# A change to a kernel

A Trainium2 kernel in raw Bass. Each change is traced through the code before it is run; then its result is given, and at the end why.

## The inputs

From the reference program:

~~~python
D_MODEL = 1024
BATCH = 1
SEQ = 512
DEPTH = 1
DEC_BATCH = 8
DEC_SEQ = 4
PAST_LEN = 2048
PAGE_SIZE = 128
MLA_HEADS = 8
Q_LORA = 384
KV_LORA = 256
NOPE_DIM = 128
ROPE_DIM = 64
V_DIM = 128
ROPE_THETA = 10000.0
Q_BLOCK = 128
SSM_HEADS = 32
SSM_HEAD_DIM = 64
D_INNER = SSM_HEADS * SSM_HEAD_DIM
SSM_GROUPS = 4
HEADS_PER_GROUP = SSM_HEADS // SSM_GROUPS
D_STATE = 128
CONV_W = 4
CONV_DIM = D_INNER + 2 * SSM_GROUPS * D_STATE
SSD_BLOCK = 128
N_MEM = 256
MEM_HEADS = 4
MEM_HEAD_DIM = 256
MEM_WIDTH = MEM_HEADS * MEM_HEAD_DIM
D_FF = 4 * D_MODEL
N_BRANCH = 3
ALPHA = (2 * DEPTH) ** 0.25
BETA = (8 * DEPTH) ** -0.25
LN_EPS = 1e-5
RMS_EPS = 1e-6
IN_SIZES = (Q_LORA, KV_LORA, ROPE_DIM, D_INNER, CONV_DIM, SSM_HEADS, MEM_WIDTH, N_BRANCH * D_MODEL)
D_IN = Q_LORA + KV_LORA + ROPE_DIM + D_INNER + CONV_DIM + SSM_HEADS + MEM_WIDTH + N_BRANCH * D_MODEL
kernel_name = "hybrid_mla_ssd_mem_decoder_step"
F32 = jnp.float32
~~~

The reference program's inputs, by name, type and shape:

~~~text
x_prompt: float32 [1, 512, 1024]
x_sample: float32 [8, 4, 1024]
mem_prompt: float32 [1, 256, 1024]
cache_ckv: float32 [160, 128, 256]
cache_krope: float32 [160, 128, 64]
page_table: int32 [8, 16]
cache_mem_k: float32 [8, 256, 4, 256]
cache_mem_v: float32 [8, 256, 4, 256]
state_ssm: float32 [8, 32, 64, 128]
state_conv: float32 [8, 3, 3072]
w_in: float32 [1024, 9952]
q_norm_g: float32 [384]
w_uq: float32 [384, 8, 192]
kv_norm_g: float32 [256]
w_uk: float32 [256, 8, 128]
w_uv: float32 [256, 8, 128]
conv_w: float32 [4, 3072]
conv_b: float32 [3072]
dt_bias: float32 [32]
a_log: float32 [32]
d_skip: float32 [32]
ssm_norm_g: float32 [2048]
w_mem_k: float32 [1024, 4, 256]
w_mem_v: float32 [1024, 4, 256]
b_gate: float32 [3072]
w_o_mla: float32 [1024, 1024]
w_o_ssm: float32 [2048, 1024]
w_o_mem: float32 [1024, 1024]
w_out: float32 [1024, 1024]
ln1_g: float32 [1024]
ln1_b: float32 [1024]
w_up: float32 [1024, 4096]
b_up: float32 [4096]
w_down: float32 [4096, 1024]
b_down: float32 [1024]
ln2_g: float32 [1024]
ln2_b: float32 [1024]
~~~

## The kernel

This version passes the check below. Parts that the changes do not touch are left out, as marked.

~~~python
import numpy as np
from contextlib import ExitStack
P = 128
D_MODEL, SEQ, DEC_BATCH, DEC_SEQ = 1024, 512, 8, 4
PAGE, N_PAGES, N_POOL = 128, 16, 160
MLA_HEADS, Q_LORA, KV_LORA, NOPE, ROPE, V_DIM = 8, 384, 256, 128, 64, 128
SSM_HEADS, HEAD_DIM, GROUPS, D_STATE, CONV_W = 32, 64, 4, 128, 4
D_INNER = SSM_HEADS * HEAD_DIM
CONV_DIM = D_INNER + 2 * GROUPS * D_STATE
N_MEM, MEM_HEADS, MEM_DIM = 256, 4, 256
D_FF = 4 * D_MODEL
ALPHA = 2 ** 0.25
LN_EPS, RMS_EPS = 1e-5, 1e-6
THETA = 10000.0
NS = DEC_BATCH * DEC_SEQ
NS3 = 3 * NS
T = SEQ + NS
HT = T // 2
KC = D_MODEL // P
NB = SEQ // P
HG = SSM_HEADS // GROUPS
# ... lines 22 to 24 left out
NC = CONV_DIM // P
# ... lines 26 to 30 left out
FC = D_FF // P
RING = 4
BLOCK = 1024
# ... lines 34 to 45 left out
_V = {}
# ... lines 47 to 51 left out
        _V[name] = (at, n)
        at += n
    return at
VW = _vec_layout()
def constants():
# ... lines 57 to 80 left out
    half = ROPE // 2
    pos = np.concatenate([np.arange(SEQ), np.tile(N_PAGES * PAGE + np.arange(DEC_SEQ), DEC_BATCH)])
    inv = (np.float32(THETA) ** (-np.arange(half, dtype=np.float32) / half)).astype(np.float32)
# ... lines 84 to 94 left out
    def __init__(self, sem, start=0):
        self.sem, self.k = sem, start
    def next(self, n=1):
        self.k += n
        return self.k
# ... lines 100 to 106 left out
PHASES = [("dt", 1, 1), ("conv", 1, QC), ("ssm", GROUPS, GC + QC), ("mem_k", KC, 1), ("heads", MLA_HEADS, 5),
# ... lines 108 to 115 left out
MERGE_SPLIT = 2 * (KC - 1)
# ... lines 117 to 127 left out
CREDIT = {"acc0_free": 1, "acc1_free": 1, "blocks_begun": 8, "keys_used": 4,
# ... lines 129 to 156 left out
def program(nc, stream, x_t, mem_t, const, vec, conv_state, ssm_state, pages, ckv_rows, page_cols,
# ... lines 158 to 160 left out
    F, R, I32 = mybir.dt.float32, mybir.dt.float32r, mybir.dt.int32
    ACT, ALU, AX = mybir.ActivationFunctionType, mybir.AluOpType, mybir.AxisListType
    MUL, ADD, SUB, MAX, MIN = ALU.mult, ALU.add, ALU.subtract, ALU.max, ALU.min
    with ExitStack() as ctx:
        def sb(name, cols, dt=F, rows=P):
            return ctx.enter_context(nc.sbuf_tensor(name, [rows, cols], dt))
# ... lines 167 to 172 left out
        vecs = sb("vecs", VW)
        with ExitStack() as whole_x:
            xt = whole_x.enter_context(nc.sbuf_tensor("xt", [P, KC * T], F))
# ... lines 176 to 183 left out
        with ExitStack() as until_merged:
            def early(name, cols):
                return until_merged.enter_context(nc.sbuf_tensor(name, [P, cols], F))
# ... lines 187 to 190 left out
        with ExitStack() as for_merge:
            for_merge.enter_context(nc.sbuf_tensor("under_low", [P, (D_INNER // P + KC) * T + M_LOW_AT], F))
            m_low = for_merge.enter_context(nc.sbuf_tensor("m_low", [P, KC * T], R))
        ROUNDED_AT, ROUNDED = 18016, 6320
        with ExitStack() as rounded_work:
            rounded_work.enter_context(nc.sbuf_tensor("under_rounded", [P, (D_INNER // P + KC) * T + ROUNDED_AT], F))
            rounded = rounded_work.enter_context(nc.sbuf_tensor("rounded", [P, ROUNDED], R))
        with ExitStack() as high_parts:
            high_parts.enter_context(nc.sbuf_tensor("under_work", [P, (D_INNER // P + KC) * T], F))
# ... lines 200 to 202 left out
        f_parts = sb("f_parts", 2 * FC // 2 * T + 4 * BLOCK, R)
# ... lines 204 to 208 left out
        def V(name, j=0):
            at, n = _V[name]
            return vecs[:, at + j:at + j + 1]
        def chunks(tensor, n):
            return tensor[:, 0:n * T].rearrange("p (c t) -> p c t", t=T)
        X, BR, AT = chunks(xt, KC), chunks(branch, D_INNER // P), chunks(attended, KC)
# ... lines 215 to 222 left out
        sem = {name: ctx.enter_context(nc.semaphore(name)) for name in SEMAPHORES}
# ... lines 224 to 227 left out
            def next(self, name, n=1):
                return self.of[name].next(n)
            def value(self, name):
                return self.of[name].value()
            def skip(self, name, n=1):
                self.of[name].next(n)
# ... lines 234 to 382 left out
        assert k.at <= after_heads
# ... lines 384 to 386 left out
        M_SCALE = MEM_DIM ** -0.5
        assert mv_at <= M_LOW_AT and M_LOW_AT + KC * T <= mv_at + 2 * 1024 + (NB + 1) * GW
        X0_AT = 2752
        assert N_MEM <= X0_AT and X0_AT + 2 * KC * T <= after_heads
        X0_H, X0_L = (f_parts[:, X0_AT + i * KC * T:X0_AT + (i + 1) * KC * T].rearrange("p (c t) -> p c t", t=T)
# ... lines 392 to 395 left out
        k = Carver(f_parts, 2 * FC // 2 * T + 4 * BLOCK)
        HALF_F = FC // 2
        hid_h, hid_l = (k(HALF_F * T).rearrange("p (c t) -> p c t", t=T) for _ in range(2))
# ... lines 399 to 416 stand in the diff
        k = Carver()
        k.at = mv_at + 2 * 1024
        assert k.at >= 2 * HALF_F * T + 4 * BLOCK
        mean, inv, neg_mean, mean_sq, x_sum, sq_part = (k(T) for _ in range(6))
        shifted = [a[:, i, 0:HT] for a, i in ((acc[0], 0), (acc[0], 1), (acc[1], 0))]
        shifted += [bank[0][:, 0:HT], bank[2][:, 0:HT], acc[1][:, 1, 0:HT], bank[1][:, 0:HT], bank[3][:, 0:HT]]
        halves = [slice(0, HT), slice(HT, T)]
        out_sq, down_sq = chunks(work, KC), BR[:, 0:KC, :]
        N_SPLIT = [t * per for name, t, per in PHASES if name in ("out", "up0", "down0", "up1", "down1")]
        block = ctx.enter_context(nc.Block())
        @block.gpsimd
        def _(pool):
            pool.memset(mark[0:1, 0:1], 0.0).then_inc(sem["acc0_free"], CREDIT["acc0_free"])
            pool.memset(act_mark[0:1, 0:1], 0.0).then_inc(sem["acc1_free"], CREDIT["acc1_free"])
            for i, name in enumerate(("blocks_begun", "keys_used", "rows_used", "split_begun")):
                pool.memset(grant[0:1, i:i + 1], 0.0).then_inc(sem[name], CREDIT[name])
            t = Counts(pool, {})
            for g in range(GROUPS):
# ... lines 435 to 459 left out
                pool.tensor_tensor(zc[0], zc[0], zc[1], ADD).then_inc(sem["pool_step"], 1)
                pool.wait_ge(sem["sq_ready"], t.next("sq_ready", 2))
                pool.tensor_tensor(zc[2], zc[2], zc[3], ADD).then_inc(sem["pool_step"], 1)
# ... lines 463 to 465 left out
                pool.tensor_tensor(sq_sum, zc[0], zc[2], ADD).then_inc(sem["sq_added"], 1)
# ... lines 467 to 488 left out
            def split_block(i):
                s, (hi, lo) = (SPLIT_FROM + i) % RING, split_of(i)
                pool.wait_ge(sem["hi_ready"], t.next("hi_ready"))
                pool.tensor_tensor(lo, ring[:, s * BLOCK:(s + 1) * BLOCK], hi.bitcast(F),
                        SUB).then_inc(sem["split_ready"], 1)
                pool.wait_ge(sem["split_ready"], t.next("split_ready"))
            pool.wait_ge(sem["mem_used"], 2 * DEC_BATCH)
# ... lines 496 to 506 stand in the diff
        def _(sp):
            block_at = Count(None)
            def load(n=1):
                for _ in range(n):
# ... lines 511 to 514 left out
                    elif at == SPLIT_FROM + RING - 1:
                        sp.wait_ge(sem["split_begun"], CREDIT["split_begun"] + 1)
                    elif at >= RING:
                        sp.wait_ge(sem["blocks_begun"], CREDIT["blocks_begun"] + at - RING + 2)
                    sp.dma_start(ring[:, s * BLOCK:(s + 1) * BLOCK],
# ... lines 520 to 537 left out
            for c in range(0, KC, 2):
                sp.dma_start(X[:, c, :], x_t[:, c, :]).then_inc(sem[f"x{c // 2}_loaded"], 16)
# ... lines 540 to 556 left out
            def begun_behind(at):
                sp.wait_ge(sem["blocks_begun"], CREDIT["blocks_begun"] + at + 2)
# ... lines 559 to 562 left out
            def cached_rows(b):
                if b:
                    sp.wait_ge(sem["rows_used"], CREDIT["rows_used"] + 4 * b - 2)
# ... lines 566 to 581 left out
            def cached_mem(n):
                i = n % 4
                if n == 0:
                    sp.wait_ge(sem["keys_used"], CREDIT["keys_used"] + 4 * DEC_BATCH)
                elif n == 1:
                    begun_behind(SPLIT_AT[AT_SPLIT - 1] + 1)
                elif n < 4:
                    sp.wait_ge(sem["rows_used"], CREDIT["rows_used"] + 4 * DEC_BATCH)
# ... lines 590 to 594 left out
            sp.wait_ge(sem["keys_used"], CREDIT["keys_used"] + 4 * DEC_BATCH)
            sp.wait_ge(sem["stored"], 4 * 16)
            sp.dma_start(mk, o["mem_k"]).then_inc(sem["mem_loaded"], 16)
            def load_x(*cs):
                for c in cs:
                    sp.dma_start(X[:, c, :], x_t[:, c, :]).then_inc(sem["x0_loaded"], 16)
# ... lines 601 to 624 left out
            for half, of in enumerate(halves):
                for c in range(KC):
                    sp.wait_ge(sem["biased"], half * KC + c + 1)
                    sp.dma_start(o["y"][:, c, of], X[:, c, of]).then_inc(sem["stored"], 16)
        @block.scalar
        def _(act):
            t = Counts(act, {"acc0_free": 1, "acc1_free": 1})
            for c in range(1, KC, 2):
                act.dma_start(X[:, c, :], x_t[:, c, :]).then_inc(sem[f"x{c // 2}_loaded"], 16)
            act.dma_start(vecs[:, :], vec).then_inc(sem["const_loaded"], 16)
# ... lines 635 to 638 left out
            def root(a):
# ... lines 640 to 642 left out
                act.activation(a, a, ACT.Exp, scale=-0.5).then_inc(sem["rstd_ready"], 1)
                t.skip("rstd_ready")
            def squares(n_sq, *parts):
                for c, of in parts:
                    act.wait_ge(sem["centred"], t.next("centred"))
                    act.activation(n_sq[:, c, of], X[:, c, of], ACT.Square).then_inc(sem["squared"], 1)
            def mean_square(half):
                of = halves[half]
                act.wait_ge(sem["norm_summed"], t.next("norm_summed"))
                act.activation(mean_sq[:, of], bank[half][:, 0:HT], ACT.Square,
                        scale=1.0 / D_MODEL).then_inc(sem["mean_sq_ready"], 1)
            def inverse_of_half(half):
                of = halves[half]
                act.wait_ge(sem["var_ready"], t.next("var_ready"))
                act.activation(inv[:, of], inv[:, of], ACT.Ln, bias=C("eps")).then_inc(sem["act_step"], 1)
# ... lines 658 to 675 stand in the diff
                last = i - (3 if i < GROUP_SPLIT else 2)
                if last >= 0:
                    act.wait_ge(sem["blocks_begun"], CREDIT["blocks_begun"] + SPLIT_AT[last] + 2)
                act.wait_ge(sem[f"weights_in_slot{s}"], 16 * loaded_before(at + 1, s))
                act.activation(w_high_of(i), ring[:, s * BLOCK:(s + 1) * BLOCK], ACT.Copy).then_inc(sem["hi_ready"], 1)
                t.skip("hi_ready")
            def round_chunks(high_parts, whole, cs):
                for c in cs:
                    act.activation(high_parts[c], whole[:, c, :], ACT.Copy).then_inc(sem["rounded"], 1)
            def split_block(i):
# ... lines 686 to 692 stand in the diff
                act.wait_ge(sem["hi_ready"], t.next("hi_ready"))
            t.skip("acc0_ready"), t.skip("acc0_free")
            act.wait_ge(sem["dt_v"], t.next("dt_v"))
            act.activation(dtw["u"], dtw["abs"], ACT.Exp, scale=-1.0).then_inc(sem["dt_u"], 1)
            act.wait_ge(sem["dt_u"], t.next("dt_u"))
            act.activation(na[:, 0:1], V("alog")[0:SSM_HEADS], ACT.Exp).then_inc(sem["dt_u"], 1)
# ... lines 699 to 751 left out
            for g in range(GROUPS):
                def z_read(hp):
# ... lines 754 to 760 left out
                    act.activation(v2(zth[j]), accv(a), ACT.Tanh, scale=0.5).then_inc(sem[f"acc{a}_free"], 1)
                    t.skip(f"acc{a}_free")
                def group_root():
# ... lines 764 to 766 left out
                    act.activation(rstd, rstd, ACT.Exp, scale=-0.5).then_inc(sem["g_rstd_ready"], 1)
                def decays(h):
# ... lines 769 to 772 left out
                    for c in range(NB):
                        act.activation(toks(d, c), toks(r, c), ACT.Relu, scale=-1.0,
                                bias=cum_tm[:, c, g * HG + h:g * HG + h + 1]).then_inc(sem["act_step"], 1)
                    act.wait_ge(sem["act_step"], t.next("act_step", NB))
                    act.activation(d, d, ACT.Exp, scale=-1.0).then_inc(sem["decay_exp"], 1)
# ... lines 778 to 899 left out
            def read_gate(branch_i, j):
                act.wait_ge(sem["acc0_ready"], t.next("acc0_ready"))
                act.wait_ge(sem["acc1_free"], t.value("acc1_free"))
                act.activation(v2(gate), accv(0), ACT.Tanh, scale=0.5, bias=bias_of(branch_i, j)).then_inc(sem["acc0_free"], 1)
# ... lines 904 to 927 left out
            def cached_rows(b):
                if b:
                    act.wait_ge(sem["rows_used"], CREDIT["rows_used"] + 4 * b)
# ... lines 931 to 939 left out
            for b in range(DEC_BATCH):
# ... lines 941 to 952 left out
                act.activation(s_w, s_diff, ACT.Exp, scale=A_SCALE).then_inc(sem["s_w_ready"], 1)
# ... lines 954 to 956 left out
                act.activation(v2(gates[:, b, :]), accv(1), ACT.Tanh, scale=0.5,
                        bias=bias_of(0, b)).then_inc(sem["acc1_free"], 1)
# ... lines 959 to 967 left out
            for h in range(MEM_HEADS):
                for qb in range(NB):
                    act.wait_ge(sem["max_ready"], t.next("max_ready"))
                    act.activation(m_prob[qb], bank[qb // 2][:, qb % 2 * N_MEM:(qb % 2 + 1) * N_MEM], ACT.Exp,
                            scale=M_SCALE, bias=m_stats[qb][:, 1:2],
# ... lines 973 to 994 left out
            for c in range(KC):
                act.activation(X0_H[:, c, :], X[:, c, :], ACT.Copy).then_inc(sem["rounded"], 1)
# ... lines 997 to 1002 left out
            for c in range(KC):
                act.activation(M_L[:, c, :], BR[:, c, :], ACT.Copy).then_inc(sem["rounded"], 1)
            t.skip("rounded", 2 * KC)
            split_block(1)
            act.wait_ge(sem["acc1_ready"], t.value("acc1_ready"))
            for c in range(KC):
                act.wait_ge(sem["low_even"], t.next("low_even", 4 * KC + 1 if c == 0 else 1))
                act.activation(M_H[:, c, :], BR[:, c, :], ACT.Copy).then_inc(sem["high_ready"], 1)
            for j in range(1, KC):
                read_gate(2, j)
                split_block(2 * j)
                if j < KC - 1:
                    split_block(2 * j + 1)
# ... lines 1016 to 1018 left out
            for i in range(1, 6):
                split_block(MERGE_SPLIT + i)
            squares(out_sq, *((c, whole) for c in range(3)))
# ... lines 1022 to 1038 stand in the diff
            squares(down_sq, *((c, whole) for c in range(3)))
            for c in range(3, KC - 1):
                if c > 3:
                    squares(down_sq, (c - 1, whole))
                split_block(last + 2 * c + 2)
                split_block(last + 2 * c + 3)
            squares(down_sq, (KC - 2, whole), (7, halves[0]))
# ... lines 1046 to 1054 stand in the diff
            t = Counts(dve, {"acc0_free": 1, "acc1_free": 1})
            dve.wait_ge(sem["const_loaded"], 2 * 16)
            dve.wait_ge(sem["state_and_ids_loaded"], 2 * 16)
            dve.wait_ge(sem["acc0_free"], 1)
            def maxima(pairs, scale, signal):
                for scores, stats in pairs:
                    m = dve.reduce_max(stats[:, 0:1], scores, AX.X)
                m.then_inc(sem["dve_step"], 1)
                dve.wait_ge(sem["dve_step"], t.next("dve_step"))
                for _, stats in pairs:
                    dve.tensor_scalar(stats[:, 1:2], stats[:, 0:1], -scale, None, MUL).then_inc(sem[signal], 1)
            def weights(p, stats, exped, signal):
                dve.wait_ge(sem[exped], t.next(exped))
                dve.reciprocal(stats[:, 3:4], stats[:, 2:3]).then_inc(sem["dve_step"], 1)
                dve.wait_ge(sem["dve_step"], t.next("dve_step"))
                dve.tensor_scalar(p, p, stats[:, 3:4], None, MUL).then_inc(sem[signal], 1)
            def sums(n_sq, prepare, add):
                for c in range(3):
# ... lines 1073 to 1076 left out
                    if c == 1:
                        dve.tensor_tensor(x_sum, X[:, 0, :], X[:, 1, :], ADD).then_inc(sem["partly_summed"], 1)
# ... lines 1079 to 1084 left out
                for c in range(3):
                    dve.tensor_tensor(X[:, c, :], X[:, c, :], mean, SUB).then_inc(sem["centred"], 1)
                t.skip("centred", 3)
                prepare(3).then_inc(sem["dve_step"], 1)
                dve.wait_ge(sem["dve_step"], t.next("dve_step"))
                for c in range(3, KC - 1):
                    p = c % 2
                    dve.wait_ge(sem[f"acc{p}_ready"], t.next(f"acc{p}_ready"))
                    dve.tensor_tensor(v2(X[:, c, :]), v2(X[:, c, :]), accv(p), ADD).then_inc(sem["centred"], 1)
# ... lines 1094 to 1096 left out
                    dve.tensor_tensor(x_sum, X[:, 2, :] if c == 3 else x_sum, X[:, c, :],
                            ADD).then_inc(sem["dve_step"], 1)
                    dve.wait_ge(sem["dve_step"], t.next("dve_step"))
                    for j in range(1, 4) if c == 3 else (c,):
                        dve.wait_ge(sem["squared"], t.next("squared", 2 if j == 1 else 1))
                        dve.tensor_tensor(sq_part, n_sq[:, 0, :] if j == 1 else sq_part, n_sq[:, j, :],
                                ADD).then_inc(sem["partly_summed" if j == KC - 2 else "dve_step"], 1)
                        if j < KC - 2:
                            dve.wait_ge(sem["dve_step"], t.next("dve_step"))
                t.skip("partly_summed")
            def add_last(half):
                x7, ready = X[:, KC - 1, halves[half]], "acc1_ready" if half else "half_ready"
                dve.wait_ge(sem[ready], t.next(ready))
                dve.tensor_tensor(x7, x7, acc[1][:, half, 0:HT], ADD).then_inc(sem["centred"], 1)
                t.skip("centred"), t.skip("squared")
            def stats_of_half(half):
                of = halves[half]
                dve.wait_ge(sem["mean_sq_ready"], t.next("mean_sq_ready"))
                t.skip("norm_summed")
                dve.scalar_tensor_tensor(out=inv[:, of], in0=bank[2 + half][:, 0:HT], scalar=1.0 / D_MODEL,
                        in1=mean_sq[:, of], op0=MUL, op1=SUB).then_inc(sem["var_ready"], 1)
                t.skip("var_ready")
                dve.tensor_scalar(neg_mean[:, of], bank[half][:, 0:HT], -1.0 / D_MODEL, None,
                        MUL).then_inc(sem["neg_mean_ready"], 1)
                dve.wait_ge(sem["neg_mean_ready"], t.next("neg_mean_ready"))
# ... lines 1122 to 1127 stand in the diff
                stats_of_half(0)
                recentre(0, 0)
                add_last(1)
                dve.wait_ge(sem["centred"], t.value("centred"))
                dve.tensor_copy(mark[0:1, 0:1], mark[0:1, 0:1]).then_inc(sem["acc1_free"], 1)
                t.skip("acc1_free")
                recentre(1, 0)
                dve.wait_ge(sem["rstd_ready"], t.next("rstd_ready"))
                for n, (c, half) in enumerate(items):
                    if n + 2 < len(items):
# ... lines 1138 to 1171 stand in the diff
                    ADD).then_inc(sem["acc0_free"], 1)
            dve.wait_ge(sem["acc0_free"], t.next("acc0_free"))
            dve.scalar_tensor_tensor(out=w["abs"], in0=w["v"], scalar=-1.0, in1=w["v"], op0=MUL,
                    op1=MAX).then_inc(sem["dt_v"], 1)
            dve.wait_ge(sem["dt_v"], t.next("dt_v"))
            dve.wait_ge(sem["dt_u"], t.next("dt_u", 2))
            dve.tensor_scalar(w["w"], w["u"], 1.0, None, ADD).then_inc(sem["dt_v"], 1)
            dve.wait_ge(sem["dt_v"], t.next("dt_v"))
            dve.tensor_scalar(w["d"], w["w"], -1.0, None, ADD).then_inc(sem["dve_step"], 1)
            dve.wait_ge(sem["dve_step"], t.next("dve_step"))
            dve.tensor_scalar(w["e"], w["d"], 0.0, None, ALU.is_equal).then_inc(sem["dve_step"], 1)
            dve.wait_ge(sem["dve_step"], t.next("dve_step"))
            dve.tensor_tensor(w["d"], w["d"], w["e"], ADD).then_inc(sem["dve_step"], 1)
            dve.wait_ge(sem["dve_step"], t.next("dve_step"))
            dve.reciprocal(w["r"], w["d"]).then_inc(sem["dve_step"], 1)
            dve.wait_ge(sem["dve_step"], t.next("dve_step"))
            dve.tensor_tensor(w["r"], w["r"], w["u"], MUL).then_inc(sem["dve_step"], 1)
            dve.wait_ge(sem["dve_step"], t.next("dve_step"))
            dve.wait_ge(sem["dt_u"], t.next("dt_u"))
            dve.tensor_tensor(w["ln"], w["ln"], w["e"], ADD).then_inc(sem["dve_step"], 1)
            dve.wait_ge(sem["dve_step"], t.next("dve_step"))
            dve.tensor_tensor(w["r"], w["r"], w["ln"], MUL).then_inc(sem["dve_step"], 1)
            dve.wait_ge(sem["dve_step"], t.next("dve_step"))
            dve.tensor_scalar(w["dt"], w["v"], 0.0, None, MAX).then_inc(sem["dve_step"], 1)
            dve.wait_ge(sem["dve_step"], t.next("dve_step"))
            dve.tensor_tensor(w["dt"], w["dt"], w["r"], ADD).then_inc(sem["dve_step"], 1)
            dve.wait_ge(sem["dve_step"], t.next("dve_step"))
            dve.tensor_scalar(na[:, 1:2], na[:, 0:1], -1.0, None, MUL).then_inc(sem["dve_step"], 1)
            dve.wait_ge(sem["dve_step"], t.next("dve_step"))
            dve.tensor_scalar(w["dta"], w["dt"], na[:, 1:2], None, MUL).then_inc(sem["dve_step"], 1)
            dve.wait_ge(sem["dve_step"], t.next("dve_step"))
            dve.tensor_tensor_scan(w["cum"], C("scanmask")[0:SSM_HEADS, :], w["dta"], 0.0, MUL,
                    ADD).then_inc(sem["dve_step"], 1)
            dve.wait_ge(sem["dve_step"], t.next("dve_step"))
            dve.tensor_copy(w["e"][:, 0:P].rearrange("h (o t) -> h o t", t=NS), w["cum"][:, SEQ:T].rearrange(
# ... lines 1207 to 1212 stand in the diff
            for j in range(2):
                dve.memset(ext[j][:, 0:3], 0.0)
            dve.wait_ge(sem["dve_step"], t.next("dve_step"))
            dve.wait_ge(sem["state_and_ids_loaded"], 2 * 16)
            def conv(g, q, between=None):
# ... lines 1218 to 1222 left out
                        DEC_SEQ:EXT_S], 1.0, None, MUL).then_inc(sem["dve_step"], 1)
                dve.wait_ge(sem["dve_step"], t.next("dve_step"))
                tap = lambda i: vecs[:, w0 + ch * CONV_W + i:w0 + ch * CONV_W + i + 1]
                c = cacc[j][:, 0:CL]
                dve.tensor_scalar(c, ext[j][:, 0:CL], tap(0), V("convb", ch), MUL, ADD).then_inc(sem["dve_step"], 1)
                dve.wait_ge(sem["dve_step"], t.next("dve_step"))
                for i in range(1, CONV_W):
# ... lines 1230 to 1232 left out
                    dve.scalar_tensor_tensor(out=c, in0=ext[j][:, i:i + CL], scalar=tap(i), in1=c, op0=MUL,
                            op1=ADD).then_inc(sem[signal], 1)
                    dve.wait_ge(sem[signal], t.next(signal))
            def finish(g, q):
# ... lines 1237 to 1241 left out
                dve.scalar_tensor_tensor(out=out[:, SEQ:T].rearrange("p (b t) -> p b t", t=DEC_SEQ), in0=new(th[j]),
                        scalar=1.0, in1=new(cacc[j]), op0=ADD, op1=MUL).then_inc(sem["conv_ready"], 1)
# ... lines 1244 to 1252 left out
                        NB * SSM_HEADS:(NB + 1) * SSM_HEADS]).then_inc(sem["dve_step"], 1)
            dve.wait_ge(sem["dve_step"], t.next("dve_step", 2))
# ... lines 1255 to 1262 left out
            dve.tensor_tensor(wb_tm[0:NS3, NB, :], bank[3][0:NS3, 0:SSM_HEADS], cum_tm[0:NS3, NB, :],
                    SUB).then_inc(sem["cum_ready"], 1)
# ... lines 1265 to 1269 left out
                    MUL).then_inc(sem["dve_step"], 1)
            dve.wait_ge(sem["dve_step"], t.next("dve_step"))
            conv(0, 4)
            finish(0, 3)
            def rest_of_chunks(low, whole, high_parts, cs):
                for c in cs:
                    dve.wait_ge(sem["rounded"], t.next("rounded"))
                    dve.tensor_tensor(low[c], whole[:, c, :], high_parts[c].bitcast(F), SUB).then_inc(sem["low_even"], 1)
            def rest_of_head_block(i):
# ... lines 1279 to 1281 left out
                dve.tensor_tensor(ring_parts[:, of], ring[:, of], w_high_of(i).bitcast(F), SUB).then_inc(sem["split_ready"], 1)
# ... lines 1283 to 1296 left out
            for g in range(GROUPS):
# ... lines 1298 to 1313 left out
                def turned_samples():
# ... lines 1315 to 1322 left out
                    dve.tensor_tensor(xw_s[NS:2 * NS, :], xw_full, xw_s[NS:2 * NS, :].bitcast(F),
                            SUB).then_inc(sem["xw_s_ready"], 1)
# ... lines 1325 to 1349 left out
                dve.tensor_tensor(dec_new, dec_new, cum_tm[0:NS, NB, g * HG:(g + 1) * HG].rearrange("p (h o) -> p h o",
                        o=1).broadcast_to([NS, HG, NS]), SUB).then_inc(sem["dve_step"], 1)
                dve.wait_ge(sem["dve_step"], t.next("dve_step"))
# ... lines 1353 to 1363 left out
                                P), MUL).then_inc(sem["dve_step"], 1)
                        dve.wait_ge(sem["dve_step"], t.next("dve_step"))
# ... lines 1366 to 1512 left out
                            1.0, None, MUL).then_inc(sem["dve_step"], 1)
                    dve.wait_ge(sem["dve_step"], t.next("dve_step"))
# ... lines 1515 to 1529 left out
                    m.then_inc(sem["dve_step"], 1)
                    dve.wait_ge(sem["dve_step"], t.next("dve_step"))
# ... lines 1532 to 1541 left out
                    dve.memset(q_rot_b, 0.0).then_inc(sem["dve_step"], 1)
                    dve.wait_ge(sem["dve_step"], t.next("dve_step"))
# ... lines 1544 to 1558 left out
                dve.wait_ge(sem["dve_step"], t.next("dve_step"))
                dve.reduce_max(s_stat[:, 0:1], bank[0][:, :], AX.X).then_inc(sem["dve_step"], 1)
                dve.wait_ge(sem["dve_step"], t.next("dve_step"))
                dve.reduce_max(s_stat[0:NS, 1:2], s_new, AX.X).then_inc(sem["dve_step"], 1)
                dve.wait_ge(sem["dve_step"], t.next("dve_step"))
                dve.tensor_tensor(s_stat[0:NS, 0:1], s_stat[0:NS, 0:1], s_stat[0:NS, 1:2],
                        MAX).then_inc(sem["dve_step"], 1)
                dve.wait_ge(sem["dve_step"], t.next("dve_step"))
# ... lines 1567 to 1580 left out
                dve.reduce_max(s_top, over(bank[1][0:1, 2 * NS:2 * NS + P]), AX.X).then_inc(sem["dve_step"], 1)
                dve.wait_ge(sem["dve_step"], t.next("dve_step"))
# ... lines 1583 to 1586 left out
                dve.tensor_tensor(s_coef, s_w, bank[1][0:1, 2 * NS + P:2 * NS + 2 * P], MUL).then_inc(sem["dve_step"], 1)
                dve.wait_ge(sem["dve_step"], t.next("dve_step"))
                dve.reduce_sum(s_total, over(s_coef), AX.X).then_inc(sem["dve_step"], 1)
                dve.wait_ge(sem["dve_step"], t.next("dve_step"))
                dve.reciprocal(s_total, s_total).then_inc(sem["dve_step"], 1)
                dve.wait_ge(sem["dve_step"], t.next("dve_step"))
# ... lines 1593 to 1597 left out
                dve.tensor_copy(s_stat[:, 5:6], bank[1][:, 2 * NS + 2 * P:2 * NS + 2 * P + 1]).then_inc(sem["dve_step"], 1)
                dve.wait_ge(sem["dve_step"], t.next("dve_step"))
# ... lines 1600 to 1628 left out
                dve.tensor_tensor(MG[:, j, :], MG[:, j, :], product, ADD).then_inc(sem["dve_step"], 1)
                dve.wait_ge(sem["dve_step"], t.next("dve_step"))
# ... lines 1631 to 1661 left out
                dve.wait_ge(sem["rounded"], t.next("rounded"))
                dve.tensor_tensor(X0_L[:, c, :], X[:, c, :], X0_H[:, c, :].bitcast(F), SUB).then_inc(sem["low_even"], 1)
# ... lines 1664 to 1669 left out
                dve.wait_ge(sem["rounded"], t.next("rounded"))
                dve.tensor_tensor(M_L[:, c, :], BR[:, c, :], M_L[:, c, :].bitcast(F), SUB).then_inc(sem["low_even"], 1)
            for j in range(KC):
# ... lines 1673 to 1679 left out
                dve.tensor_tensor(m, m, product, ADD).then_inc(sem["dve_step"], 1)
                dve.wait_ge(sem["dve_step"], t.next("dve_step"))
                dve.tensor_scalar(hi, m, 0.5, None, MUL).then_inc(sem["dve_step"], 1)
                dve.wait_ge(sem["dve_step"], t.next("dve_step"))
                dve.scalar_tensor_tensor(out=MG_L[:, j, :], in0=m, scalar=0.5, in1=hi.bitcast(F), op0=MUL,
                        op1=SUB).then_inc(sem["mg_ready"], 1)
# ... lines 1686 to 1698 left out
            for half in range(2):
                for i in range(HALF_F // 4):
                    for p in range(4):
# ... lines 1702 to 1704 left out
                        dve.tensor_scalar(v2(r), accv(p % 2), b, 0.0, ADD, MAX).then_inc(sem[f"acc{p % 2}_free"], 1)
                        dve.wait_ge(sem[f"acc{p % 2}_free"], t.next(f"acc{p % 2}_free"))
                        dve.tensor_tensor(q, r, r, MUL).then_inc(sem["dve_step"], 1)
                        dve.wait_ge(sem["dve_step"], t.next("dve_step"))
                        hi, lo = (a[:, bass.ds(4 * i + p, 1), :].rearrange("p o t -> p (o t)") for a in (hid_h,
                                hid_l))
                        dve.tensor_scalar(hi, q, 1.0, None, MUL).then_inc(sem["dve_step"], 1)
                        dve.wait_ge(sem["dve_step"], t.next("dve_step"))
                        dve.tensor_tensor(lo, q, hi.bitcast(F), SUB).then_inc(sem["hidden_ready"], 1)
# ... lines 1714 to 1717 left out
                for c in range(KC):
                    x = X[:, c, :]
                    dve.tensor_scalar(x, x, ALPHA, V("bdown", c), MUL, ADD).then_inc(sem["dve_step"], 1)
                    dve.wait_ge(sem["dve_step"], t.next("dve_step"))
# ... lines 1722 to 1726 left out
        def _(pe):
# ... lines 1728 to 1733 left out
            def project(p, x, n_blocks=1, width=HT, between=None, read=None):
                pe.wait_ge(sem[f"acc{p}_free"], t.next(f"acc{p}_free"))
                for b in range(n_blocks):
                    w = next_block()
                    for half in range(2):
                        if half and between:
                            between()
                        for k in range(KC):
                            kk = b * KC + k
# ... lines 1743 to 1791 left out
            def sums_of_half(n_sq, half):
                of = halves[half]
                if half == 0:
                    pe.wait_ge(sem["centred"], t.next("centred", 7))
                    t.skip("squared", 7)
                pe.wait_ge(sem["centred"], t.next("centred"))
                pe.matmul(bank[half][:, 0:HT], C("ones"), X[:, KC - 1, of], start=False, stop=True)
                pe.wait_ge(sem["squared"], t.next("squared"))
                m = pe.matmul(bank[2 + half][:, 0:HT], C("ones"), n_sq[:, KC - 1, of], start=False, stop=True)
                m.then_inc(sem["norm_summed"], 1)
            def part_and_first_sums(n_sq):
                part_sums()
                sums_of_half(n_sq, 0)
            def recentre_last_half():
                of = halves[1]
                def chunk(c):
                    pe.matmul(shifted[c], C("ident"), X[:, c, of], start=True, stop=False)
                def less_mean(c):
                    pe.matmul(shifted[c], C("ident"), neg_mean[:, of], start=False, stop=True).then_inc(sem["shifted"], 1)
# ... lines 1811 to 1820 stand in the diff
                        chunk(c)
                    less_mean(c)
            def products(acc_half, wh, wl, xh, xl, k, kk, last, of):
                for n, (w, x) in enumerate(((wh, xh), (wh, xl), (wl, xh))):
                    m = pe.matmul(acc_half, w[:, k * P:(k + 1) * P], x[:, kk, of], start=kk == 0 and n == 0,
                                  stop=kk == last and n == 2)
                    if n == 0:
                        first = m
                return first, m
            def project_parts(p, xh, xl, n_blocks=1, chunk_ready=None, between=None):
                pe.wait_ge(sem[f"acc{p}_free"], t.next(f"acc{p}_free"))
                for b in range(n_blocks):
# ... lines 1833 to 1838 stand in the diff
                                pe.wait_ge(sem[chunk_ready], t.next(chunk_ready))
# ... lines 1840 to 1847 stand in the diff
            def project_last_chunk_last(xh, xl):
                pair = [split_of(splits.next() - 1) for _ in range(2)]
                for p in range(2):
                    pe.wait_ge(sem[f"acc{p}_free"], t.next(f"acc{p}_free"))
                    pe.wait_ge(sem["split_ready"], t.next("split_ready"))
                    for half, of in enumerate(halves):
                        for k in range(KC - 1):
                            if p == 0 and half == 0:
                                pe.wait_ge(sem["mg_ready"], t.next("mg_ready"))
                            first, m = products(acc[p][:, half, 0:HT], *pair[p], xh, xl, k, k, KC - 1, of)
                            if (p, half, k) == (0, 0, 0):
                                first.then_inc(sem["split_begun"], 1)
                pe.wait_ge(sem["mg_ready"], t.next("mg_ready"))
                for p in range(2):
                    for half, of in enumerate(halves):
                        first, m = products(acc[p][:, half, 0:HT], *pair[p], xh, xl, KC - 1, KC - 1, KC - 1, of)
# ... lines 1864 to 1870 stand in the diff
                    pe.wait_ge(sem["split_ready"], t.next("split_ready"))
                for half, of in enumerate(halves):
                    for k in range(KC):
                        name = "low_odd" if k % 2 else "low_even"
                        pe.wait_ge(sem[name], t.next(name))
                        for p in range(2):
                            first, m = products(acc[p][:, half, 0:HT], *pair[p], xh, xl, k, k, KC - 1, of)
                            if p == half and k == half * (KC - 1):
# ... lines 1879 to 1884 stand in the diff
                if k % 2 == 0:
                    pe.wait_ge(sem[f"x{k // 2}_loaded"], 32)
                for half in range(2):
                    m = pe.matmul(acc[0][0:SSM_HEADS, half, 0:HT], w[:, k * SSM_HEADS:(k + 1) * SSM_HEADS],
                                  X[:, k, half * HT:(half + 1) * HT], start=k == 0, stop=k == KC - 1)
# ... lines 1890 to 1892 left out
            of_x = lambda c: X[:, c, :]
# ... lines 1894 to 2318 left out
            for j in range(1, KC):
                project_parts(0, X0_H, X0_L, chunk_ready="low_even" if j == 1 else None)
                project_parts(1, M_H, M_L, chunk_ready="high_ready" if j == 1 else None)
            t.skip("low_even", KC)
            project_last_chunk_last(MG_H, MG_L)
            for c in range(2, KC):
# ... lines 2325 to 2332 stand in the diff
                for c in range(KC):
                    project_parts(c % 2, hid_h, hid_l, 2, chunk_ready="hidden_ready" if c == 0 else None,
                                  between=(lambda: part_and_first_sums(down_sq)) if half and c == KC - 1 else None)
                    if half and c == 2:
                        shift_sums()
            recentre_last_half()
def lay_out(a):
    def tiles(w):
        k, n = w.shape
        return w.reshape(k // BLOCK, KC, P, n // P, P).transpose(3, 0, 2, 1, 4).reshape(n // P, k // BLOCK, P, BLOCK)
    w_in = a["w_in"]
    sizes = (Q_LORA, KV_LORA, ROPE, D_INNER, CONV_DIM, SSM_HEADS, MEM_HEADS * MEM_DIM, 3 * D_MODEL)
    cq, ckv, kr, z, xbc, dt, mq, gates = np.split(w_in, np.cumsum(sizes)[:-1], axis=1)
    order = [c for g in range(GROUPS) for c in [*range(g * GC, g * GC + GC), D_INNER // P + g, D_INNER // P + GROUPS + g]]
    blocks = []
    add = lambda x: blocks.extend(x.reshape(-1, P, BLOCK))
# ... lines 2349 to 2390 left out
    for half in range(2):
# ... lines 2392 to 2409 left out
    cs = a["state_conv"].reshape(DEC_BATCH, 3, NC, P)[:, :, order].transpose(3, 2, 0, 1)
# ... lines 2411 to 2453 left out
~~~

## The check

Each version is built for the chip and then run in the instruction-level simulator with its race detector on. The run must end, and the outputs must be finite and agree with the reference within bounds. A version can fail by a data race, a semaphore race, a deadlock, NaN or inf, wrong values, a read of memory that it has not written, or a refusal by the build. The simulator fills memory that was never written with NaN and refuses most reads of bytes that still belong to an earlier tile.

## Change 1, to the kernel above

~~~diff
--- before.py
+++ after.py
@@ -399,18 +399,19 @@
         split = [[k(BLOCK) for _ in range(2)] for _ in range(2)]
         THIRD_AT = 12576
         third_out = [f_parts[:, THIRD_AT + i * BLOCK:THIRD_AT + (i + 1) * BLOCK] for i in range(2)]
-        FIRST_UP_AT = KC * T
-        first_up = [f_parts[:, FIRST_UP_AT + i * BLOCK:FIRST_UP_AT + (i + 1) * BLOCK] for i in range(2)]
-        assert FIRST_UP_AT + 2 * BLOCK <= THIRD_AT
+        UP_AT = KC * T
+        third_of_up, first_of_up = ([f_parts[:, UP_AT + (2 * n + i) * BLOCK:UP_AT + (2 * n + i + 1) * BLOCK]
+                for i in range(2)] for n in range(2))
+        assert UP_AT + 4 * BLOCK <= THIRD_AT and UP_AT + 2 * BLOCK <= HALF_F * T
         third_up = [mg_parts[:, 4 * T + i * BLOCK:4 * T + (i + 1) * BLOCK] for i in range(2)]
         assert after_heads + 2 * T <= THIRD_AT and THIRD_AT + 2 * BLOCK <= keys_at
         def split_of(i):
             if i < MERGE_SPLIT:
                 return split[i % 2]
-            if i == MERGE_SPLIT + KC + 2:
-                return first_up
+            if MERGE_SPLIT + KC <= i < MERGE_SPLIT + KC + 3:
+                return (first_of_up, third_out, third_of_up)[i - MERGE_SPLIT - KC]
             n = (i - MERGE_SPLIT) % 3
-            return split[n] if n < 2 else third_out if i <= MERGE_SPLIT + KC else third_up
+            return split[n] if n < 2 else third_out if i < MERGE_SPLIT + KC else third_up
         X_H, X_L = chunks(x_parts, 2 * KC)[:, 0:KC, :], chunks(x_parts, 2 * KC)[:, KC:2 * KC, :]
         k = Carver(attended, KC * T)
         relu, square = [k(T) for _ in range(2)], [k(T) for _ in range(2)]
@@ -496,11 +497,6 @@
             t.skip("rounded", 5 * KC), t.skip("hi_ready", HEAD_SPLIT), t.skip("split_ready", HEAD_SPLIT)
             for i in range(MERGE_SPLIT + N_SPLIT[0] + 3):
                 split_block(i)
-            for of in halves:
-                for c in range(1, KC, 2):
-                    pool.wait_ge(sem["rounded"], t.next("rounded", 2))
-                    pool.tensor_tensor(X_L[:, c, of], X[:, c, of], X_H[:, c, of].bitcast(F),
-                            SUB).then_inc(sem["low_odd"], 1)
             for i in range(MERGE_SPLIT + N_SPLIT[0] + 3, MERGE_SPLIT + sum(N_SPLIT)):
                 split_block(i)
         @block.sync
@@ -658,18 +654,16 @@
                 act.wait_ge(sem["act_step"], t.next("act_step"))
                 act.activation(inv[:, of], inv[:, of], ACT.Exp, scale=-0.5).then_inc(sem["rstd_ready"], 1)
                 t.skip("rstd_ready")
-            def gain_bias_and_rounded(cs, half):
+            def biased_and_rounded(cs, half):
                 of = halves[half]
                 for c in cs:
                     act.wait_ge(sem["scaled"], t.next("scaled"))
-                    act.activation(X_H[:, c, of], X[:, c, of], ACT.Identity, scale=V("ln1g", c), bias=V("ln1b", c))
-                    act.activation(X[:, c, of], X[:, c, of], ACT.Identity, scale=V("ln1g", c),
-                            bias=V("ln1b", c)).then_inc(sem["rounded"], 1)
-            def gain_bias(gain, bias, parts):
-                for c, of in parts:
+                    act.activation(X_H[:, c, of], X[:, c, of], ACT.Identity, bias=V("ln1b", c)).then_inc(sem["rounded"], 1)
+            def biased(cs, half):
+                of = halves[half]
+                for c in cs:
                     act.wait_ge(sem["scaled"], t.next("scaled"))
-                    act.activation(X[:, c, of], X[:, c, of], ACT.Identity, scale=V(gain, c),
-                            bias=V(bias, c)).then_inc(sem["biased"], 1)
+                    act.activation(X[:, c, of], X[:, c, of], ACT.Identity, bias=V("ln2b", c)).then_inc(sem["biased"], 1)
             def round_head_block(i):
                 at = SPLIT_AT[i]
                 s = at % RING
@@ -686,7 +680,9 @@
                 s, (hi, _) = (SPLIT_FROM + i) % RING, split_of(i)
                 if i < MERGE_SPLIT + 2:
                     act.wait_ge(sem["split_begun"], CREDIT["split_begun"] + i)
-                elif i != MERGE_SPLIT + N_SPLIT[0] + 2:
+                elif i == MERGE_SPLIT + KC + 1:
+                    act.wait_ge(sem["split_begun"], CREDIT["split_begun"] + i - 2)
+                elif i not in (MERGE_SPLIT + KC, MERGE_SPLIT + KC + 2):
                     act.wait_ge(sem["split_begun"], CREDIT["split_begun"] + i - 1)
                 act.wait_ge(sem[f"weights_in_slot{s}"], t.next(f"weights_in_slot{s}", 16))
                 act.activation(hi, ring[:, s * BLOCK:(s + 1) * BLOCK], ACT.Copy).then_inc(sem["hi_ready"], 1)
@@ -1022,17 +1018,20 @@
             split_block(MERGE_SPLIT + 6)
             for c in range(3, KC - 1):
                 squares(out_sq, (c, whole))
-                split_block(MERGE_SPLIT + c + 4)
+                if c == 3:
+                    split_block(MERGE_SPLIT + 7)
+                if c < 6:
+                    split_block(MERGE_SPLIT + c + 5)
             squares(out_sq, (7, halves[0]))
             mean_square(0)
             inverse_of_half(0)
             squares(out_sq, (7, halves[1]))
-            gain_bias_and_rounded((0, 1), 0)
+            biased_and_rounded(range(4), 0)
             mean_square(1)
-            gain_bias_and_rounded((2, 3), 0)
+            biased_and_rounded((4, 5), 0)
             inverse_of_half(1)
-            gain_bias_and_rounded(range(4, KC), 0)
-            gain_bias_and_rounded(range(KC), 1)
+            biased_and_rounded((6, 7), 0)
+            biased_and_rounded(range(KC), 1)
             last = MERGE_SPLIT + sum(N_SPLIT) - 2 * KC
             for i in range(MERGE_SPLIT + N_SPLIT[0] + 3, last + 8):
                 split_block(i)
@@ -1046,9 +1045,11 @@
             mean_square(0)
             inverse_of_half(0)
             squares(down_sq, (7, halves[1]))
+            biased(range(2), 0)
             mean_square(1)
             inverse_of_half(1)
-            gain_bias("ln2g", "ln2b", [(c, of) for of in halves for c in range(KC)])
+            biased(range(2, KC), 0)
+            biased(range(KC), 1)
             act.wait_ge(sem["stored"], t.next("stored", 2 * KC * 16))
         @block.vector
         def _(dve):
@@ -1122,6 +1123,16 @@
             def recentre(c, half):
                 x = X[:, c, halves[half]]
                 dve.tensor_tensor(x, x, neg_mean[:, halves[half]], ADD).then_inc(sem["recentred"], 1)
+            def scale(gain, c, half, x):
+                of = halves[half]
+                dve.scalar_tensor_tensor(out=X[:, c, of], in0=x, scalar=V(gain, c), in1=inv[:, of], op0=MUL,
+                        op1=MUL).then_inc(sem["scaled"], 1)
+                t.skip("scaled")
+            def rest(c, half):
+                of = halves[half]
+                dve.wait_ge(sem["rounded"], t.next("rounded"))
+                dve.scalar_tensor_tensor(out=X_L[:, c, of], in0=X[:, c, of], scalar=V("ln1b", c),
+                        in1=X_H[:, c, of].bitcast(F), op0=ADD, op1=SUB).then_inc(sem["low_odd" if c % 2 else "low_even"], 1)
             def normalize_for_up():
                 items = [(c, half) for half in range(2) for c in range(KC)]
                 add_last(0)
@@ -1138,34 +1149,31 @@
                         recentre(*items[n + 2])
                     if n == KC:
                         dve.wait_ge(sem["rstd_ready"], t.next("rstd_ready"))
-                    x = X[:, c, halves[half]]
                     dve.wait_ge(sem["recentred"], t.next("recentred"))
-                    dve.tensor_tensor(x, x, inv[:, halves[half]], MUL).then_inc(sem["scaled"], 1)
-                    t.skip("scaled")
-                    if c % 2:
-                        dve.wait_ge(sem["rounded"], t.next("rounded", 1 if n == 1 else 2))
-                        dve.tensor_tensor(X_L[:, c - 1, halves[half]], X[:, c - 1, halves[half]],
-                                X_H[:, c - 1, halves[half]].bitcast(F), SUB).then_inc(sem["low_even"], 1)
-                    if n == 1:
+                    scale("ln1g", c, half, X[:, c, halves[half]])
+                    if n:
+                        rest(*items[n - 1])
+                    if n == 4:
                         stats_of_half(1)
+                rest(*items[-1])
             def normalize_result():
                 add_last(0)
                 stats_of_half(0)
                 for c in range(3):
                     recentre(c, 0)
                 add_last(1)
-                for c in range(3, KC):
-                    recentre(c, 0)
-                stats_of_half(1)
                 dve.wait_ge(sem["rstd_ready"], t.next("rstd_ready"))
                 for c in range(KC):
-                    x = X[:, c, halves[0]]
                     dve.wait_ge(sem["recentred"], t.next("recentred"))
-                    dve.tensor_tensor(x, x, inv[:, halves[0]], MUL).then_inc(sem["scaled"], 1)
+                    scale("ln2g", c, 0, X[:, c, halves[0]])
+                    if c + 3 < KC:
+                        recentre(c + 3, 0)
+                    if c == 2:
+                        stats_of_half(1)
                 dve.wait_ge(sem["rstd_ready"], t.next("rstd_ready"))
                 for c in range(KC):
                     dve.wait_ge(sem["shifted"], t.next("shifted"))
-                    dve.tensor_tensor(X[:, c, halves[1]], shifted[c], inv[:, halves[1]], MUL).then_inc(sem["scaled"], 1)
+                    scale("ln2g", c, 1, shifted[c])
             w = dtw
             dve.wait_ge(sem["acc0_ready"], t.next("acc0_ready"))
             dve.tensor_scalar(v2(w["v"]), accv(0, SSM_HEADS), V("dtb")[0:SSM_HEADS], None,
@@ -1207,6 +1215,9 @@
                     "h (o t) -> h o t", o=1).broadcast_to([SSM_HEADS, 4, NS])).then_inc(sem["dt_ready"], 1)
             w0 = _V["convw"][0]
             g0 = _V["bgate"][0]
+            ln1b, bdown = (vecs[:, _V[name][0]:_V[name][0] + KC] for name in ("ln1b", "bdown"))
+            dve.scalar_tensor_tensor(out=bdown, in0=ln1b, scalar=ALPHA, in1=bdown, op0=MUL, op1=ADD).then_inc(sem["dve_step"], 1)
+            dve.wait_ge(sem["dve_step"], t.next("dve_step"))
             for halved in (vecs[:, g0:g0 + 3 * KC], vecs[:, w0:w0 + NC * (CONV_W + 1)]):
                 dve.tensor_scalar(halved, halved, 0.5, None, MUL).then_inc(sem["dve_step"], 1)
             dve.wait_ge(sem["dve_step"], t.next("dve_step"))
@@ -1811,10 +1822,9 @@
                 pe.wait_ge(sem["acc0_free"], t.next("acc0_free"))
                 for c in range(3):
                     chunk(c)
+                sums_of_half(down_sq, 1)
                 pe.wait_ge(sem["neg_mean_ready"], t.next("neg_mean_ready", 3))
-                chunk(3), chunk(4)
-                sums_of_half(down_sq, 1)
-                chunk(5)
+                chunk(3), chunk(4), chunk(5)
                 pe.wait_ge(sem["neg_mean_ready"], t.next("neg_mean_ready"))
                 for c in range(KC):
                     if c >= 6:
@@ -1833,6 +1843,8 @@
                     wh, wl = split_of(splits.next() - 1)
                     pe.wait_ge(sem["split_ready"], t.next("split_ready"))
                     for half, of in enumerate(halves):
+                        if between and b == n_blocks - 1 and half:
+                            between()
                         for k in range(KC):
                             kk = b * KC + k
                             if chunk_ready and half == 0:
@@ -1840,8 +1852,6 @@
                             first, m = products(acc[p][:, half, 0:HT], wh, wl, xh, xl, k, kk, n_blocks * KC - 1, of)
                             if half == 0 and k == 0:
                                 first.then_inc(sem["split_begun"], 1)
-                            if between and kk == n_blocks * KC - KC // 2 - 1 and half:
-                                between()
                         if between and b == n_blocks - 1 and half == 0:
                             m.then_inc(sem["half_ready"], 1)
                 m.then_inc(sem[f"acc{p}_ready"], 1)
@@ -1864,7 +1874,7 @@
                         if (p, half) == (1, 0):
                             first.then_inc(sem["split_begun"], 1)
                     m.then_inc(sem[f"acc{p}_ready"], 1)
-            def project_pair(xh, xl):
+            def project_pair(xh, xl, between):
                 pair = [split_of(splits.next() - 1) for _ in range(2)]
                 for p in range(2):
                     pe.wait_ge(sem[f"acc{p}_free"], t.next(f"acc{p}_free"))
@@ -1879,6 +1889,8 @@
                                 first.then_inc(sem["split_begun"], 1)
                             if half and k == KC - 1:
                                 m.then_inc(sem[f"acc{p}_ready"], 1)
+                        if half == 0 and k == 1:
+                            between()
             pe.wait_ge(sem["acc0_free"], t.next("acc0_free"))
             w = next_block()
             for k in range(KC):
@@ -2325,8 +2337,7 @@
                 project_parts(c % 2, MG_H, MG_L, between=(lambda: part_and_first_sums(out_sq)) if c == KC - 1 else None)
                 if c == 2:
                     shift_sums()
-            sums_of_half(out_sq, 1)
-            project_pair(X_H, X_L)
+            project_pair(X_H, X_L, between=lambda: sums_of_half(out_sq, 1))
             for half in range(2):
                 for i in range(0 if half else 2, HALF_F):
                     project_parts(i % 2, X_H, X_L)
~~~

### Trace

1. Hunks in order.
   - Split slots: M+8, M+9 and M+10 (M = MERGE_SPLIT = 14) move to `first_of_up`, `third_out` and `third_of_up` in `f_parts`.
   - Pool: its odd `X_L` block is removed (waits on `rounded`, increments of `low_odd`).
   - ACT: `biased_and_rounded` and `biased` apply no gain; X is no longer rewritten before up.
   - ACT: a new `split_begun` target for M+9, and no `split_begun` wait for M+8.
   - ACT: split blocks reordered among the squares, and new half orders.
   - DVE: `scale` and `rest` added, both normalizations rewritten, `bdown` folded once.
   - PE: `sums_of_half(down_sq, 1)` moves earlier; `between` moves to the start of half 1; `project_pair` takes a `between`.

2. Slot addresses. `UP_AT` = 8*544 = 4352. `third_of_up` is 4352..6400 and `first_of_up` 6400..8448. The asserts give 8448 <= 12576 and 6400 <= 8704. `out_sq` is `chunks(work, KC)`. If `work` and `f_parts` share a base, it ends at 4352, so it only touches the new slots. X0_H/X0_L cover 2752..11456 and do overlap them.

3. Can M+8 overwrite X0, given that ACT skips `split_begun` for it? It is issued after `squares(out_sq, (3, whole))`, which waits `centred`. That increment follows DVE's `acc1_ready` wait for out chunk 3. PE issued every X0 product before it, and the Trainium skill's TensorE page says matmuls complete in program order. Pool writes the low half only after `hi_ready`. The overlap is ordered, for M+10 as well.

4. M+9 takes `third_out`, last used by M+5. Its wait is CREDIT + (M+9) - 2 = CREDIT + M+7, so blocks up to M+6 have begun and M+5 has been read fully. M+11 (`third_up`, in `mg_parts`) waits for M+9 begun, which comes at the end of `project_pair`, past all MG reads. M+12 goes to `split[0]` (last M+6), M+13 to `split[1]` (last M+7), M+14 to `third_up` (last M+11, with M+12 begun). No slot is overwritten early.

5. Do hidden chunks hit these slots? Chunks 8 and up of `hid_h` start at 4352 and are written after up block 8. The slots hold up blocks 0 and 2, read earlier. `third_out` begins at hid_l column 12576-8704 = 3872, in chunk 7, also after block 1. Closed.

6. ACT split order: c=3 gives M+7 and M+8, c=4 gives M+9, c=5 gives M+10, c=6 none. Pool walks the same order. M+7 needs M+5 begun. PE reaches chunk 5 once DVE has read acc1 of chunk 3, and DVE's next squares are already issued. M+9 needs M+6 begun, hence acc0 of chunk 4 read, which does not wait on any later ACT instruction. No cycle in the printed lines. The loader's wait for these ring slots is left out.

7. `between` at the start of half 1: `half_ready` was attached to the last half-0 matmul of the same block just before, so `add_last(0)` can supply the `centred` that `sums_of_half(…, 0)` awaits. Chunk 6's square does not depend on chunk 7. In the down phase ACT's split last+15 waits only for last+13 begun, before chunk 7. It closes.

8. Cycle test for `project_pair`: PE needs M+8 and M+9 split, acc0 and acc1 free, then low_even #0 and low_odd #1, before `sums_of_half(out_sq, 1)`.
   - DVE frees acc1 after `add_last(1)`.
   - It runs scale 0; scale 1, rest 0; scale 2, rest 1. So PE gets its two chunks at n=2 and runs the sums.
   - ACT has issued `squares(out_sq, (7, halves[1]))` first, then rounds 0..3, then `mean_square(1)`.
   - DVE at n=4 does scale 4, rest 3, then `stats_of_half(1)`. It needs only ACT's work up to `mean_square(1)`, and ACT's 0..3 need scale 3 only.
   - ACT rounds 4 and 5 next. Scale 5 follows the stats, and `var_ready` is already posted for `inverse_of_half(1)`, which precedes items 6 and 7. At n=8 DVE's `rstd_ready` is reachable.
   
   The suspicion of a cycle closes.

9. Is half 1 recentred too early? `recentre(0, 1)` is at n=6, after `stats_of_half(1)` at n=4, which waited `neg_mean_ready`. PE's read of `X[:, 7, halves[1]]` is ordered by `norm_summed` and then `mean_sq_ready`. The sums write bank[1] and bank[3]; the open products write the acc tensors, so no accumulation group is cut within the printed naming.

10. `rounded`: ACT gives 16 increments and DVE waits 16 times, item n-1 at n and the last after the loop. The pool's count vanishes with its block and no later printed pool line waits on it. `low_even` and `low_odd` each get 8 increments in DVE order, half 0 then half 1, which is PE's order.

11. Is `rest` reading X stale? ACT waits `scaled` before reading X, and DVE waits `rounded` from ACT, so the DVE write has completed. The Trainium skill's Vector page warns that a same-engine read-after-write needs a semaphore; this chain supplies one. Recentred X is guarded by the `recentred` wait before `scale`.

12. Values: X_H = round(x*g*inv + b) and X_L = (X + b) - X_H, correct. X stays without bias. Down then forms `x*ALPHA + bdown`, with bdown replaced by ALPHA*ln1b + bdown, equal to ALPHA*(x+b)+bdown. The fold runs once on `vecs` columns after `const_loaded`, has its own `dve_step` pair, and precedes the halving of other columns.

13. Operands: `scale` with `shifted[c]` has one PSUM tensor and one SBUF tensor, within the Trainium skill's limit of one PSUM tensor input on VectorE. The SBUF tensors start at partition 0.

14. Final normalization. PE issues chunks 0..2 (acc0 halves and acc1 half 0), then the half-1 sums, whose `centred` wait covers `add_last(1)`. Chunk 5 writes acc1 half 1 only after that. Chunks 3 and 4 write bank[0] and bank[2] after the third `neg_mean_ready`; DVE's variance read precedes that increment, and ACT's read is covered by `mean_sq_ready`. Chunks 6 and 7 wait for the fourth.

15. Its cycle: ACT's `biased(range(2), 0)` needs scales 0 and 1; `mean_square(1)` needs PE's sums, which need only `add_last(1)` and the square. DVE's `stats_of_half(1)` is at c=2. Recentres 3..7 are issued at c=0..4, each before its wait. `biased` stays half 0 then half 1, matching SP's `half * KC + c + 1`. No stall.

16. Weighing: no fault found. The riskiest new access is the unguarded M+8 write over X0, closed by `act.wait_ge(sem["centred"], t.next("centred"))` inside `squares`. The remainder of risk lies in the left-out loader waits and buffer placement. The forecast is a pass.

Verdict before the run: it passes the check (chance of passing: 85 in 100).

### Result

The version passed the check.

## Why change 1 passed

A near version failed with a data race:

~~~text
RaceCondition: Single-core race (core 0)
READ(work) without proper synchronization with prior op WRITE(work) which is DVE instruction #21, but this READ is only synchronized with DVE instructions through #19.
Prior Instruction I-6443 : DVE Memset out=[dt.float32@work_set+603:[[28944, 128], [1, 3]]] mode=Const constant=0 
[cut]
~~~

From that version to this one:

~~~diff
--- before.py
+++ after.py
@@ -1218,4 +1218,5 @@
             ln1b, bdown = (vecs[:, _V[name][0]:_V[name][0] + KC] for name in ("ln1b", "bdown"))
             dve.scalar_tensor_tensor(out=bdown, in0=ln1b, scalar=ALPHA, in1=bdown, op0=MUL, op1=ADD).then_inc(sem["dve_step"], 1)
+            dve.wait_ge(sem["dve_step"], t.next("dve_step"))
             for halved in (vecs[:, g0:g0 + 3 * KC], vecs[:, w0:w0 + NC * (CONV_W + 1)]):
                 dve.tensor_scalar(halved, halved, 0.5, None, MUL).then_inc(sem["dve_step"], 1)
~~~

The new fold of `bdown` could most easily have broken the kernel. It signals `dve_step`, which the Vector code counts through `t.next("dve_step")`. Each added increment therefore has to be counted in the `t.next` of a wait, and the line after the fold does that.

The two halving instructions add two increments. Their waits are the one after the loop and the one after the two `ext[j][:, 0:3]` memsets, which signal nothing. The memsets are covered only because a later `dve_step` wait in `conv` is met by an instruction behind them.

The near version had three increments against those two waits, so every following wait asked for one too few. The wait after `conv` fills `ext` could then be met by an older increment. The message fits: its memset of three columns in `work` is Vector instruction #21, while the read is ordered only through #19. Likely #19 is the second halving, and the read is the tap-0 `tensor_scalar` of `ext[j][:, 0:CL]`, a pair the message does not name.

The counting rule comes from the code. The Trainium skill's Vector page adds that the pipeline drain does not make a same-engine read-after-write safe. A chip run was not run.

The trace in hindsight. The forecast was right. Step 12 decided it with "has its own `dve_step` pair", but it did not count the later waits or say that a missing wait would expose the `ext` memsets. Step 2 assumed a shared base for `work` and `f_parts`; steps 6 and 16 left the loader's waits open because those lines are not printed. The pass shows that those placements and waits raised no fault in the simulated schedule. It does not settle a chip run.

To carry over. When an instruction that signals a counted same-engine semaphore is added, match its increment to a `t.next` wait, then follow the later waits to any unsignalled write, such as a memset, that relies on them.
